# A change to a kernel

A Trainium2 kernel in raw Bass. Each change is traced through the code before it is run; then its result is given, and at the end why.

## The inputs

From the reference program:

~~~python
D_MODEL = 1024
BATCH = 1
SEQ = 512
DEPTH = 2
N_HEADS = 16
HEAD_DIM = 64
ATTN_WIDTH = N_HEADS * HEAD_DIM
DILATED_PATTERNS = ((128, 1), (512, 4), (2048, 16))
N_GROUPS = len(DILATED_PATTERNS)
FOX_Q_BLOCK = 128
ROT_DIM = HEAD_DIM // 4
ROPE_THETA = 500000.0
D_FF = -(-8 * D_MODEL // (3 * 256)) * 256
RMS_EPS = 1e-6
NEG_INF = -1e30
N_MIXERS = 2
N_A_LAYERS = (DEPTH + 1) // 2
N_B_LAYERS = DEPTH // 2
N_LRU = (DEPTH + 1) // 2
N_RET = DEPTH // 2
D_RNN = 3 * D_MODEL // 2
N_GATE_BLOCKS = 16
BLOCK_W = D_RNN // N_GATE_BLOCKS
CONV_W = 4
C_RG = 8.0
RET_HEADS = D_MODEL // 256
QK_HEAD = 256
V_HEAD = 2 * QK_HEAD
QK_DIM = RET_HEADS * QK_HEAD
V_DIM = RET_HEADS * V_HEAD
CHUNK = 128
ROPE_BASE = 10000.0
GN_EPS = 1e-5
_drawn_inputs = setup_inputs
def setup_inputs(seed=0):
    out = dict(first_inputs(seed))
    for name, value in second_inputs(seed + 1).items():
        if name != "x":
            out[name + "_2"] = value
    return out
def setup_inputs(seed=0):
    import zlib
    import numpy as np
    out = dict(_drawn_inputs(seed))
    spreads = {}
    factors = {'a_norm': 3.685, 'b_norm': 3.298, 'lru_b_a_2': 8.0, 'lru_b_x_2': 7.492}
    for name, (base, spread) in spreads.items():
        noise = np.random.default_rng([zlib.crc32(name.encode()), seed]).standard_normal(out[name].shape)
        drawn = base * np.exp(spread * noise) if base else spread * noise
        out[name] = __import__('jax').numpy.asarray(drawn.astype(out[name].dtype))
    for name, factor in factors.items():
        out[name] = (out[name] * factor).astype(out[name].dtype)
    return out
~~~

## The kernel

This version passes the check below. Parts that the changes do not touch are left out, as marked.

~~~python
from contextlib import ExitStack
import numpy as np
import concourse.bass as bass
from concourse import mybir
F32 = mybir.dt.float32
F32R = mybir.dt.float32r
ALU = mybir.AluOpType
ACT = mybir.ActivationFunctionType
AX = mybir.AxisListType
P = 128
T = 512
TB = T // P
D = 1024
DT = D // P
NH = 16
HD = 64
FT = 22
LT = 12
# ... lines 19 to 22 left out
RING = 5
UNIT = 8 * P
# ... lines 25 to 32 left out
VEC = {}
# ... lines 34 to 37 left out
    VEC[_name] = _n
    _n += _count
NVEC = _n
# ... lines 41 to 43 left out
GATE_BLOCKS = [(0, 0), (1, 0), (0, 1), (1, 1), (2, 1), (1, 2), (2, 2)]
def program(nc, ws, x, vec, cst, sel, turn_a, turn_r, decay, post1, out):
    with ExitStack() as ctx:
        def sem(name):
            return ctx.enter_context(nc.semaphore(name))
        top = [nc.sbuf_base + (-nc.sbuf_base) % 512]
# ... lines 50 to 62 left out
        WL = sb("WL", [P, RING, UNIT], F32R, at=ring_at)
        WH = sb("WH", [P, RING, UNIT], F32R)
        VC = sb("VC", [P, NVEC])
# ... lines 66 to 86 left out
        A_Q = a("A_Q", [P, 2, 4, T])
        keys_at = a.at
        A_K = a("A_K", [P, 2, 4, T])
# ... lines 90 to 143 left out
        gates = nc.dram_tensor("gates", (NH, T), F32, kind="Internal").ap()
        a = Arena()
        conv_at = a.at
        CH = a("CH", [P, LT, T], F32R)
        CL = a("CL", [P, LT, T], F32R)
# ... lines 149 to 151 left out
        L_R, L_I, L_A = [], [], []
# ... lines 153 to 184 left out
        PS = ctx.enter_context(nc.psum_tensor("PS", [P, 8, 512], F32))
        ident = CST[:, IDENT:IDENT + P]
        ones = CST[:, ONES:ONES + P]
        landed = [sem(f"landed{i}") for i in range(RING)]
        hi_ready = sem("hi_ready")
        lo_ready = sem("lo_ready")
        unit_used = sem("unit_used")
# ... lines 192 to 212 left out
        xr_ready, xc_ready, conv_step, ch_ready, cl_ready = (
            sem("xr_ready"), sem("xc_ready"), sem("conv_step"), sem("ch_ready"), sem("cl_ready"))
        lg_ready, lsg_ready, lgs_ready = sem("lg_ready"), sem("lsg_ready"), sem("lgs_ready")
        ls_step, ls_exp, ls_ready = sem("ls_step"), sem("ls_exp"), sem("ls_ready")
        sig_done, ae_done, q_done, sqrt_done, xs_done, ix_done, bt_done, h_done, y_done = (
            sem("sig_done"), sem("ae_done"), sem("q_done"), sem("sqrt_done"), sem("xs_done"), sem("ix_done"),
            sem("bt_done"), sem("h_done"), sem("y_done"))
# ... lines 220 to 280 left out
        first = [("merge", 0, t, j) for t in range(4) for j in range(3)]
# ... lines 282 to 285 left out
        def last(kind, *rest):
# ... lines 287 to 336 left out
        PROJECTED = [("q", 0, 0), ("q", 0, 1), ("f", 0, 0), ("k", 0, 0), ("k", 0, 1)] + [("v", 0, j) for j in range(4)]
# ... lines 338 to 391 left out
        z_step, gate_done, sq_gain, fin_done = sem("z_step"), sem("gate_done"), sem("sq_gain"), sem("fin_done")
# ... lines 393 to 437 left out
        def at_l(name, j, i):
            return U["L"] + L_ORDER.index((name, j, i))
# ... lines 440 to 442 left out
        block = ctx.enter_context(nc.Block())
        @block.sync
        def _(sp):
# ... lines 446 to 451 left out
            for u in range(UNITS):
# ... lines 453 to 457 left out
                if u >= RING:
                    sp.wait_ge(unit_used, u - RING + 1)
                parts = source(u)
                for i, part in enumerate(parts):
# ... lines 462 to 464 left out
                    sp.dma_start(slot, part).then_inc(landed[u % RING], 16)
# ... lines 466 to 472 left out
        def _(pe):
            def unit(u, kpair, hi, lo, bank, first, last, stationary, ready=None, free=None):
                s = u % RING
                pe.wait_ge(lo_ready, u + 1)
# ... lines 477 to 479 left out
                for kk, o in order:
# ... lines 481 to 485 left out
                    if stationary:
                        cols = slice(kk * T + o * P, kk * T + (o + 1) * P)
                        pairs = [(WH[:, s, cols], hi[:, k, :]), (WH[:, s, cols], lo[:, k, :]),
                                 (WL[:, s, cols], hi[:, k, :])]
                    else:
                        cols = slice(kk * T, (kk + 1) * T)
# ... lines 492 to 496 left out
                mm.then_inc(unit_used, 1)
# ... lines 498 to 528 left out
            def weight_rows(s, kk, o, hi, lo, k, bank, first, last):
                cols = slice(256 * kk + o * P, 256 * kk + (o + 1) * P)
# ... lines 531 to 533 left out
            def pair_unit(u, k0, hi, lo, bank, first, last, ready=None, every=2):
                pe.wait_ge(lo_ready, u + 1)
                for kk in range(4):
# ... lines 537 to 540 left out
                    if kk == 3:
                        mm.then_inc(unit_used, 1)
                    if kk % every == every - 1:
                        yield
            def value_unit(u, j, g, half, first, last):
                cols = WH[:, u % RING, :], WL[:, u % RING, :]
                for kk in range(2):
                    wh, wl = (c[:, kk * T:(kk + 1) * T] for c in cols)
                    for o in (2 * half, 2 * half + 1):
                        xh = token_block(XH[:, 2 * j + kk, :], g, o)
                        xl = token_block(XL[:, 2 * j + kk, :], g, o)
                        pe.matmul(PS[:, o, :], xh, wh, start=first and kk == 0, stop=False)
                        pe.matmul(PS[:, o, :], xh, wl, start=False, stop=False)
                        mm = pe.matmul(PS[:, o, :], xl, wh, start=False, stop=last and kk == 1)
                return mm
            def projected(m):
                u, g = U["A"] + 12 * m, A_BODIES[m][1]
                for n in range(4):
                    if m == 0 and n == 3:
                        pe.wait_ge(rb_var, 1)
                    elif m and n >= 2:
                        pe.wait_ge(rot_sh, 8 * m + 2 * n - 2)
                    elif m:
                        pe.wait_ge(v_ready, 4 * m - 2 + 2 * n)
                    elif n:
# ... lines 566 to 569 left out
                for j, half in ((0, 0), (1, 0), (0, 1), (1, 1), (2, 0), (2, 1), (3, 0), (3, 1)):
                    pe.wait_ge(lo_ready, u + 8 + j + 1)
                    if j == 0 and half:
                        pe.wait_ge(rot_sh, 8 * m + 8 if m else 4)
                    elif j == 0:
                        pe.wait_ge(rot_sh, 8 * m + 6 if m else 2)
                    mm = value_unit(u + 8 + j, j, g, half, j == 0, j == 3)
                    if half:
                        mm.then_inc(unit_used, 1)
                    elif j == 3:
                        mm.then_inc(v_half, 1)
                    yield
            def attend(e):
# ... lines 583 to 585 left out
                if kind == "scores":
# ... lines 587 to 591 left out
                    for qb, kbs, c in segs:
                        for h in range(2):
                            rows = slice(HD * h, HD * h + HD)
                            mm = pe.matmul(PS[:, bank + h, c:c + P * len(kbs)], A_Q[rows, m % 2, pair, qb * P:(qb + 1) * P],
                                           A_K[rows, m % 2, pair, kbs[0] * P:(kbs[-1] + 1) * P], start=True, stop=True)
                    mm.then_inc(front_done, 1)
                elif kind == "turned":
# ... lines 599 to 606 left out
                elif kind == "values":
# ... lines 608 to 614 left out
                    for qb, kbs, c in segs:
                        for j, kb in enumerate(kbs):
                            for h in range(2):
                                col = HD * (2 * pair + h)
                                mm = pe.matmul(PS[HD * h:HD * h + HD, O_BANK, qb * P:(qb + 1) * P],
                                               A_V[:, kb, col:col + HD], A_PT[:, h, c + j * P:c + (j + 1) * P],
                                               start=j == 0, stop=j == len(kbs) - 1)
                    mm.then_inc(pv_done, 1)
                elif kind == "weights":
# ... lines 624 to 630 left out
                elif kind == "turn":
# ... lines 632 to 635 left out
                elif kind == "merge" and ENTRIES[e][1]:
# ... lines 637 to 639 left out
                    pe.wait_ge(front_used, FRONT[ENTRIES.index(("turn", half))] + 1)
# ... lines 641 to 666 left out
            for q in range(4):
# ... lines 668 to 672 left out
                pe.wait_ge(lo_ready, u + 1)
                for kk in range(2):
                    k = 2 * (q % 2) + kk
                    x_ready(1)(4 + k)
                    for o in range(4):
                        cols = slice(kk * T + o * P, kk * T + (o + 1) * P)
# ... lines 679 to 681 left out
                        pe.matmul(bank, WH[:, u % RING, cols], A_YH[:, k, :], start=k == 0, stop=False)
                        pe.matmul(bank, WH[:, u % RING, cols], A_YL[:, k, :], start=False, stop=False)
                        mm = pe.matmul(bank, WL[:, u % RING, cols], A_YH[:, k, :], start=False, stop=k == 3)
                        if kk == 1 and o == 3:
                            mm.then_inc(unit_used, 1)
# ... lines 687 to 693 left out
            def swiglu(layer, v, s):
                f, dn = U[f"F{layer}"], U[f"D{layer}"]
                first = 4 * layer
                for j in range(11):
# ... lines 698 to 700 left out
                    group(f + 4 * j, 4, XH, XL, first if j % 2 == 0 else 4 - first, ready=x_ready(v),
                          between=None if j else {3: lambda: statistics(s, 7 - first)},
# ... lines 703 to 707 left out
                for d in range(2):
                    if d:
                        pe.wait_ge(u_ready, 11 * layer + 11)
                    group(dn + 11 * d, 11, HH, HL, first if d else 4 - first, ready=hidden)
# ... lines 712 to 719 left out
            pe.wait_ge(lo_ready, u + 3)
            pe.wait_ge(r_done, 19)
            s = (u + 2) % RING
            for k in range(DT):
                cols = slice(k * P, (k + 1) * P)
                pe.matmul(PS[:, 6, :], WH[:, s, cols], XH[:, k, :], start=k == 0, stop=False)
                pe.matmul(PS[:, 6, :], WH[:, s, cols], XL[:, k, :], start=False, stop=False)
                mm = pe.matmul(PS[:, 6, :], WL[:, s, cols], XH[:, k, :], start=False, stop=k == DT - 1)
            mm.then_inc(unit_used, 1)
# ... lines 729 to 737 left out
            def forget_values(half, banks, steps):
                first = U["BF"] + PROJECTED.index(("v", half, 0))
                for j in range(4):
                    u = first + j
                    pe.wait_ge(lo_ready, u + 1)
                    for pair in range(2):
                        if j == 0 and half:
                            pe.wait_ge(bq_ready, 10 + 2 * pair)
                        for kk in range(2):
                            k = 2 * j + kk
                            for o in (2 * pair, 2 * pair + 1):
                                bank = PS[:, banks[o], :]
                                xh, xl = XH[:, k, o * P:(o + 1) * P], XL[:, k, o * P:(o + 1) * P]
                                wh, wl = (w[:, u % RING, kk * T:(kk + 1) * T] for w in (WH, WL))
# ... lines 752 to 756 left out
                            if kk == 1 and pair == 1:
                                mm.then_inc(unit_used, 1)
# ... lines 759 to 763 left out
            for j, _ in enumerate(forget_values(0, (0, 1, 6, 7), False)):
# ... lines 765 to 770 left out
            def forget_projected():
                for i, (name, c, j) in enumerate(PROJECTED[9:]):
                    u = U["BF"] + 9 + i
                    if name == "v":
                        if j == 0:
                            yield from forget_values(1, (0, 1, 2, 3), True)
                        continue
# ... lines 778 to 782 left out
                    elif j == 0:
# ... lines 784 to 789 left out
                for d in range(2):
# ... lines 791 to 797 left out
                    pe.wait_ge(lo_ready, u + 3)
                    for i in range(2):
                        for kk in range(2):
                            ready(4 + kk)
                            for o in range(2):
                                cols = slice(kk * T + 256 * i + o * P, kk * T + 256 * i + (o + 1) * P)
                                hi, lo = B_OH[:, 4 + kk, :], B_OL[:, 4 + kk, :]
                                bank, s = PS[:, 2 * i + o, :], (u + 2) % RING
                                pe.matmul(bank, WH[:, s, cols], hi, start=False, stop=False)
                                pe.matmul(bank, WH[:, s, cols], lo, start=False, stop=False)
                                mm = pe.matmul(bank, WL[:, s, cols], hi, start=False, stop=kk == 1)
                            if kk == 1 and i == 1:
                                mm.then_inc(unit_used, 1)
                            elif kk == 1:
                                mm.then_inc(o_half, 1)
                            yield
            def forget(entry):
                kind, n = entry[0], entry[1]
                p, qb = divmod(n, 4)
                if kind == "scores":
# ... lines 818 to 823 left out
                    for h in range(2):
                        rows = slice(HD * h, HD * h + HD)
                        mm = pe.matmul(PS[:, S_BANK + h, 0:P * (qb + 1)], B_Q[rows, tile, qb * P:(qb + 1) * P],
                                       B_K[rows, tile, 0:P * (qb + 1)], start=True, stop=True)
                    mm.then_inc(s_done, 1)
                elif kind == "turned":
# ... lines 830 to 837 left out
                elif kind == "values":
# ... lines 839 to 843 left out
                    for j in range(qb + 1):
                        for h in range(2):
                            col = HD * (2 * (p % 4) + h)
                            mm = pe.matmul(PS[HD * h:HD * h + HD, O_BANK, qb * P:(qb + 1) * P],
                                           B_V[:, p // 4, j, col:col + HD], B_PT[:, h, j * P:(j + 1) * P],
# ... lines 849 to 871 left out
            def first_product(j):
                def free(o):
                    if j == 1 and o == 2:
                        pe.wait_ge(rb_var, 6)
                    if j == 2 and o == 0:
                        pe.wait_ge(xr_ready, 4)
                group(at_l("x", j, 0), 4, XH, XL, 4 * (j % 2), ready=None if j else x_ready(6),
                      between=None if j else {3: two_norms}, free=free)
            def gate_product(j, a, b):
                if a == 0:
                    if j:
                        pe.wait_ge(lg_ready, 4 * j)
                    else:
                        pe.wait_ge(xr_ready, 12)
                for i in range(a, b):
                    unit(at_l("g", j, i), i, XH, XL, 0, i == 0, i == 3, True)
            def block_products(j):
                pe.wait_ge(ch_ready, 3 * j + 3)
                pe.wait_ge(cl_ready, 3 * j + 3)
                if j:
# ... lines 892 to 914 stand in the diff
            gate_product(0, 0, 4)
            block_products(1)
            gate_product(1, 0, 2)
            block_products(2)
            gate_product(1, 2, 4)
            block_products(3)
            gate_product(2, 0, 4)
            pe.wait_ge(sig_done, 24)
            def recurrent(k):
                pe.wait_ge(ch_ready, LT + k + 1)
                pe.wait_ge(cl_ready, LT + k + 1)
            def by_tile(b, units, k0, hi, lo, bank, first, last):
                for i, u in enumerate(units):
                    if b == 0:
                        pe.wait_ge(lo_ready, u + 1)
                    for kk in range(2):
                        k = k0 + 2 * i + kk
                        xh, xl = stationary_x(hi, k, b), stationary_x(lo, k, b)
                        wh, wl = (w[:, u % RING, kk * T:(kk + 1) * T] for w in (WH, WL))
                        yield k
                        ends = last and i == len(units) - 1 and kk == 1
                        pe.matmul(PS[:, bank + b, :], xh, wh, start=first and i == 0 and kk == 0, stop=False)
                        pe.matmul(PS[:, bank + b, :], xh, wl, start=False, stop=False)
                        mm = pe.matmul(PS[:, bank + b, :], xl, wh, start=False, stop=ends)
                    if b == TB - 1:
                        mm.then_inc(unit_used, 1)
                    elif ends and hi is CH:
# ... lines 942 to 948 left out
            def gate_tile(b, units, k0, first, last):
                for k in by_tile(b, units, k0, XH, XL, 0, first, last):
                    pe.wait_ge(xt_hi, 8 * b + k + 1)
                    pe.wait_ge(xt_lo, 8 * b + k + 1)
            for j in range(4):
                unit(U["LO"] + j, j, CH, CL, 4, j == 0, False, False, recurrent)
            pe.wait_ge(lg_ready, 12)
            for j in range(3):
                unit(U["LO"] + 4 + j, j, CH, CL, 0, j == 0, False, False)
            for j in range(4, 6):
                unit(U["LO"] + 3 + j, j, CH, CL, 4, False, j == 5, False, recurrent)
            for b in range(TB):
                for _ in by_tile(b, [U["LO"] + 9 + i for i in range(3)], 6, CH, CL, 0, False, True):
# ... lines 962 to 986 left out
            def last_values(u, bank):
                s = u % RING
                pe.wait_ge(lo_ready, u + 1)
                for o in range(TB):
                    for kk in range(2):
                        xh, xl = stationary_x(XH, 6 + kk, o), stationary_x(XL, 6 + kk, o)
                        wh, wl = (w[:, s, kk * T:(kk + 1) * T] for w in (WH, WL))
# ... lines 994 to 998 left out
                mm.then_inc(unit_used, 1)
# ... lines 1000 to 1050 left out
            for b in range(TB):
                for j in range(4, 8):
                    u = U["RO"] + 8 + j
                    if b == 0:
                        pe.wait_ge(lo_ready, u + 1)
                    for kk in range(2):
                        yh, yl = (y[:, 2 * j + kk, b * P:(b + 1) * P] for y in (YH, YL))
                        wh, wl = (w[:, u % RING, kk * T:(kk + 1) * T] for w in (WH, WL))
# ... lines 1059 to 1062 left out
        @block.scalar
        def _(act):
            halved = [0]
            def split(end):
                for u in range(halved[0], min(end, UNITS)):
                    s = u % RING
                    act.wait_ge(landed[s], LANDED[u])
                    nc.scalar.activation(WH[:, s, :], WR[:, s, :], ACT.Copy).then_inc(hi_ready, 1)
                halved[0] = max(halved[0], end)
            def build_x(v, version, gain, before, ks=range(DT)):
                for k in ks:
                    act.wait_ge(r_done, 8 * version + k + 1)
                    if k == ks[0]:
                        act.wait_ge(unit_used, before)
                    nc.scalar.activation(XH[:, k, :], R[:, k, :], ACT.Copy,
                                         scale=VC[:, VEC[gain] + k:VEC[gain] + k + 1]).then_inc(x_hi, 1)
# ... lines 1079 to 1081 left out
            act.dma_start(VC[:, :], vec).then_inc(vec_in, 16)
            act.wait_ge(vec_in, 16)
            nc.scalar.activation(RB[:, T:T + 4], VC[:, 0:4], ACT.Copy).then_inc(act_warm, 1)
            def attend(e):
                if ENTRIES[e][0] == "scores":
                    _, m, i = ENTRIES[e]
                    pair, segs, n = item(m, i)
                    for h in range(2):
                        act.wait_ge(nm_ready, 2 * n + h + 1)
                        for qb, kbs, c in segs:
                            w = slice(c, c + P * len(kbs))
                            x = nc.scalar.activation(A_P[:, n % 2, h, w], A_P[:, n % 2, h, w], ACT.Exp,
                                                     bias=stat(m, 0, 2 * pair + h, qb),
                                                     accum_out=stat(m, 1, 2 * pair + h, qb))
                        x.then_inc(p_ready, 1)
                elif ENTRIES[e][0] == "turned" and ENTRIES[e][3] == 1:
# ... lines 1098 to 1104 left out
                elif ENTRIES[e][0] == "values" and ENTRIES[e][1] == 5:
# ... lines 1106 to 1112 left out
                elif ENTRIES[e][0] == "weights":
                    act.wait_ge(w_diff, 2 * ENTRIES[e][1] + 2)
                    nc.scalar.activation(A_W, A_W, ACT.Exp).then_inc(w_exp, 1)
                elif ENTRIES[e] == ("turn", 0):
# ... lines 1117 to 1120 left out
                elif ENTRIES[e][0] == "fetch":
# ... lines 1122 to 1128 left out
                    for h in range(2):
                        act.dma_start(A_WB[k % 3][HD * h:HD * h + HD, :],
                                      weight_rows_out[row + h, :].partition_broadcast(HD)).then_inc(row_in[k % 3], 16)
                elif ENTRIES[e][0] == "turn":
                    act.wait_ge(front_done, FRONT[e] + 1)
                    nc.scalar.activation(A_WH[:, :], PS[:, BANK[e], :], ACT.Copy).then_inc(st_hi, 1)
                elif ENTRIES[e][0] == "low":
# ... lines 1136 to 1138 left out
            def x_high(ks):
                for k in ks:
                    act.wait_ge(x_turned, k + 1)
                    nc.scalar.activation(XH[:, k, :], PS[:, 2 + k % 6, :], ACT.Copy,
                                         scale=VC[:, VEC["a_norm"] + k:VEC["a_norm"] + k + 1]).then_inc(x_hi, 1)
# ... lines 1144 to 1163 left out
            for m in range(6):
                u = U["A"] + 12 * m
                for i in range(24):
# ... lines 1167 to 1178 left out
                    if i >= 22:
# ... lines 1180 to 1184 left out
                        else:
                            act.wait_ge(unit_used, u + 12)
# ... lines 1187 to 1189 left out
                    if m == 5 and i == 22:
                        act.wait_ge(unit_used, u + 10)
# ... lines 1192 to 1195 left out
            for i in range(24):
                split(ao + (i // 4 if i < 16 else i // 2 - 4) + 4)
                if i == 5:
                    act.wait_ge(qk_ready, 48)
                    for g in range(3):
                        nc.scalar.activation(A_SEL[:, g, :].rearrange("p (h j) -> p h j", h=8),
                                             CST[:, IDENT + 32 * g:IDENT + 32 * g + 8].unsqueeze(2)
                                             .to_broadcast([P, 8, HD]), ACT.Copy).then_inc(sel_ready, 1)
# ... lines 1204 to 1208 left out
            def swiglu(layer, s):
# ... lines 1210 to 1212 left out
                for j in range(11):
# ... lines 1214 to 1218 left out
                    nc.scalar.activation(F_S[:, :, :], F_G[:, :, :], ACT.Sigmoid).then_inc(sg_ready, 1)
# ... lines 1220 to 1235 left out
            act.dma_start(gates, B_NC[:, :]).then_inc(gate_out, 16)
            split(bf + 11)
            def gate(p):
                act.dma_start(B_CB[:, 2 * (p % 2):2 * (p % 2) + 2, :], gates[2 * p:2 * p + 2, :].partition_broadcast(P))\
# ... lines 1240 to 1243 left out
            def forget_values(half, banks, pair):
# ... lines 1245 to 1247 left out
                else:
                    act.wait_ge(unit_used, bf + PROJECTED.index(("v", half, 3)) + 1)
                for o in (2 * pair, 2 * pair + 1):
                    nc.scalar.activation(B_V[:, half, o, :], PS[:, banks[o], :], ACT.Copy, scale=rstd_col(0, o))\
                        .then_inc(v_ready, 1)
            def forget(entry):
                kind, n = entry[0], entry[1]
                p, qb = divmod(n, 4)
                if kind == "scores":
                    for h in range(2):
                        act.wait_ge(nm_ready, B_FROM + 2 * n + h + 1)
                        tile = B_P[:, n % 3, h, 0:P * (qb + 1)]
                        nc.scalar.activation(tile, tile, ACT.Exp, bias=B_NM[:, n % 3, h:h + 1],
                                             accum_out=B_DEN[:, n % 3, h:h + 1]).then_inc(p_ready, 1)
                elif kind == "gate":
                    gate(n)
                elif kind == "turned" and entry[2] == 1:
# ... lines 1265 to 1269 left out
                elif kind == "values" and qb == 3:
# ... lines 1271 to 1287 left out
            for k in range(DT):
# ... lines 1289 to 1291 left out
                if k == 0:
                    act.wait_ge(unit_used, U["F1"] + 44)
                nc.scalar.activation(XH[:, k, :], R[:, k, :], ACT.Copy, scale=GV[:, 1, k:k + 1]).then_inc(x_hi, 1)
                if k % 4 == 3:
                    for n in range(k - 3, k + 1):
                        if n >= 4:
                            act.wait_ge(sq_sum, 28 + 2 * max(n - 4, 1))
                        c = VEC["final"] + n
                        nc.scalar.activation(L_SG[:, n % 4, :], R[:, n, :], ACT.Square, scale=VC[:, c:c + 1])\
                            .then_inc(sq_gain, 1)
            split(U["L"] + 8)
            act.wait_ge(rb_var, 6)
            nc.scalar.activation(RB[:, 0:T], RB[:, 0:T], ACT.Sqrt).then_inc(rb_std, 1)
            nc.scalar.activation(L_X[:, 0, :], L_X[:, 0, :], ACT.Sqrt).then_inc(rb_std, 1)
            act.wait_ge(ls_step, 1)
            nc.scalar.activation(L_S[:, 1, :], L_S[:, 0, :], ACT.Exp, scale=-1.0).then_inc(ls_exp, 1)
            def last_tap(c):
                act.wait_ge(xr_ready, c + 1)
                if c >= 4:
                    act.wait_ge(cl_ready, c - 3)
                nc.scalar.activation(L_XC[:, c % 4, :], L_XR[:, c % 4, 3:T + 3], ACT.Identity,
                                     scale=VC[:, VEC["conv3"] + c:VEC["conv3"] + c + 1],
                                     bias=VC[:, VEC["conv_b"] + c:VEC["conv_b"] + c + 1]).then_inc(xc_ready, 1)
            def conv_high(c):
# ... lines 1316 to 1337 stand in the diff
                r, a = L_R[j % 2], L_A[j % 2]
                for o in range(3):
                    c = 3 * j + o
                    nc.scalar.activation(a[:, o, :], r[:, o, :], ACT.Exp, scale=L_S[:, 5, c:c + 1]).then_inc(ae_done, 1)
                act.wait_ge(ae_done, 6 * j + 3)
                for o in range(3):
                    c = 3 * j + o
                    nc.scalar.activation(r[:, o, :], r[:, o, :], ACT.Tanh, scale=L_S[:, 7, c:c + 1]).then_inc(ae_done, 1)
            def decay_squares(j):
                act.wait_ge(ae_done, 6 * j + 3)
                act.wait_ge(ix_done, j + 1)
                nc.scalar.activation(L_W[:, 3 * j:3 * j + 3, :], L_A[j % 2][:, :, :], ACT.Square).then_inc(e_done, 1)
            def energy_root(j):
                tiles = L_W[:, 3 * j:3 * j + 3, :]
                act.wait_ge(q_done, j + 1)
                nc.scalar.activation(tiles, tiles, ACT.Sqrt).then_inc(sqrt_done, 1)
            def out_sigmoids(j):
                for o in range(4):
# ... lines 1356 to 1358 left out
                    nc.scalar.activation(L_SG[:, o, :], L_G[:, o, :], ACT.Sigmoid).then_inc(lsg_ready, 1)
            def recurrent_high(j):
                act.wait_ge(y_done, j + 1)
                for c in range(4 * j, 4 * j + 4):
                    nc.scalar.activation(CH[:, c, :], L_W[:, c, :], ACT.Copy).then_inc(ch_ready, 1)
# ... lines 1364 to 1368 left out
                    split(u + 4 * j + 9 + o)
                    conv_high(4 * j + o)
            split(u + 17)
            last_tap(8)
            gate_sigmoids(0, 0, 2)
            last_tap(9)
            gate_sigmoids(0, 2, 3)
            last_tap(10)
            gate_sigmoids(0, 3, 4)
            last_tap(11)
            split(u + 18)
            conv_high(8)
            gate_sigmoids(0, 4, 6)
            conv_high(9)
            decays(0)
            conv_high(10)
            conv_high(11)
# ... lines 1386 to 1391 stand in the diff
            split(u + 22)
            out_sigmoids(0)
            split(u + 24)
            decays(1)
            decay_squares(1)
            split(u + 25)
            energy_root(1)
            gate_sigmoids(2, 0, 3)
            split(u + 26)
            gate_sigmoids(2, 3, 6)
            split(u + 28)
            decays(2)
            recurrent_high(0)
            decay_squares(2)
            split(u + 29)
            gate_sigmoids(3)
            out_sigmoids(1)
# ... lines 1409 to 1421 left out
            act.wait_ge(unit_used, U["LO"] + 9)
# ... lines 1423 to 1428 left out
            def mixed_normal(b):
                if b < TB - 1:
                    act.wait_ge(lo_done, b + 1)
                else:
                    act.wait_ge(unit_used, U["LO"] + 12)
# ... lines 1434 to 1444 left out
            def tile_high(b):
                for k in range(DT):
                    act.wait_ge(lo_added, 8 * b + k + 1)
                    c = VEC["pre1"] + k
                    nc.scalar.activation(XH[:, k, b * P:(b + 1) * P], R[:, k, b * P:(b + 1) * P], ACT.Copy,
                                         scale=VC[:, c:c + 1]).then_inc(xt_hi, 1)
# ... lines 1451 to 1479 left out
            for h in range(RH):
# ... lines 1481 to 1486 left out
                if h:
                    outputs_high(h - 1)
                    split(u + 12)
                    act.wait_ge(unit_used, u + 8)
# ... lines 1491 to 1496 left out
                for b in range(TB):
# ... lines 1498 to 1501 left out
                    nc.scalar.activation(R_SG[:, b % 2, :], PS[:, gates_at + b, :], ACT.Sigmoid,
# ... lines 1503 to 1506 left out
                for b in range(TB):
                    if b < TB - 1:
                        act.wait_ge(rv_done, 3 * h + b + 1)
                    else:
                        act.wait_ge(unit_used, u + 12)
# ... lines 1512 to 1518 left out
                for b in range(TB):
                    if 4 * h + b >= 2:
                        act.wait_ge(ry_ready, 4 * h + b - 1)
                    nc.scalar.activation(R_SG[:, b % 2, :], PS[:, own + b, :], ACT.Identity,
                                         scale=R_ST[:, 12 + b:13 + b], bias=R_ST[:, 16 + b:17 + b])\
# ... lines 1524 to 1529 left out
            for d in range(2):
                if d == 0:
                    act.wait_ge(unit_used, U["RO"] + 8)
# ... lines 1533 to 1543 left out
        @block.gpsimd
        def _(pool):
            def squares(s, src, ready, i=None, before=None):
                i = s if i is None else i
                before = 8 * i if before is None else before
                for k in range(DT):
                    ready(k)
                    if k == 0:
# ... lines 1552 to 1554 left out
                        continue
# ... lines 1556 to 1586 left out
            def rotate(m, n):
                r, g = 8 * m + n, A_BODIES[m][1]
                dst = by_step((A_Q if n < 4 else A_K)[:, m % 2, n % 4, :], g)
# ... lines 1590 to 1593 left out
                nc.gpsimd.tensor_tensor(dst, dst, steps_of(A_SH[:, r % 2, :], g), ALU.add).then_inc(qk_ready, 1)
# ... lines 1595 to 1624 left out
            for g in range(B_STEPS):
                for entry in B_SPOT.get(g, ()):
# ... lines 1627 to 1634 left out
                    elif entry[0] == "mask":
# ... lines 1636 to 1665 left out
        @block.vector
        def _(dve):
            tt, stt, ts = nc.vector.tensor_tensor, nc.vector.scalar_tensor_tensor, nc.vector.tensor_scalar
            lowered = [0]
            def split(end):
                for u in range(lowered[0], min(end, UNITS)):
                    s = u % RING
                    dve.wait_ge(hi_ready, u + 1)
                    tt(WL[:, s, :], WR[:, s, :], WH[:, s, :].bitcast(F32), ALU.subtract).then_inc(lo_ready, 1)
                lowered[0] = max(lowered[0], end)
            def x_low(v, gain, k):
                dve.wait_ge(x_hi, 8 * v + k + 1)
                dve.wait_ge(r_done, 8 * VERSION[v] + k + 1)
                stt(XL[:, k, :], R[:, k, :], VC[:, VEC[gain] + k:VEC[gain] + k + 1], XH[:, k, :].bitcast(F32),
# ... lines 1680 to 1691 left out
            def add_out(v, gain, end, unit_step, late=False, banks=(0, 4)):
                for d in range(2):
# ... lines 1694 to 1697 left out
                    dve.wait_ge(unit_used, end[d])
                    for k in range(4 * d, 4 * d + 4):
                        r_inc(tt(R[:, k, :], R[:, k, :], PS[:, banks[d] + k % 4, :], ALU.add))
# ... lines 1701 to 1707 left out
            final, pre0 = VC[:, VEC["final"]:VEC["final"] + DT], VC[:, VEC["pre0"]:VEC["pre0"] + DT]
            tt(GV[:, 0, :], final, final, ALU.mult).then_inc(gv_ready, 1)
            tt(GV[:, 1, :], final, pre0, ALU.mult).then_inc(gv_ready, 1)
            for k in range(DT):
                dve.wait_ge(x_hi, k + 1)
                c = VEC["a_norm"] + k
                stt(XL[:, k, :], PS[:, 2 + k % 6, :], VC[:, c:c + 1], XH[:, k, :].bitcast(F32), ALU.mult, ALU.subtract)\
# ... lines 1715 to 1733 left out
            def weigh(half):
# ... lines 1735 to 1741 left out
                if half:
                    dve.wait_ge(front_done, FRONT[ENTRIES.index(("weights", 1))] + 1)
# ... lines 1744 to 1761 left out
            def attend(e):
                kind, bank = ENTRIES[e][0], BANK[e]
                if kind == "scores":
# ... lines 1765 to 1768 left out
                    blocks = slice(segs[0][0], segs[-1][0] + 1)
# ... lines 1770 to 1837 left out
            def turn(m, n):
                r = 8 * m + n
                dve.wait_ge(unit_used, U["A"] + 12 * m + 2 * (n // 2) + 2)
# ... lines 1841 to 1844 left out
                dst = by_step((A_Q if n < 4 else A_K)[:, m % 2, n % 4, :], g)
                tt(dst, steps_of(tile, g), steps_of(A_COS[:, :], g), ALU.mult).then_inc(rot_a, 1)
# ... lines 1847 to 1878 left out
            for i in range(24):
# ... lines 1880 to 1884 left out
                if i % 4 == 3 and i < 16:
                    q = i // 4
                    dve.wait_ge(unit_used, ao + q + 1)
# ... lines 1888 to 1896 left out
            for d in range(2):
                split(ao + 8 + 2 * d + 2)
                dve.wait_ge(unit_used, ao + 6 + 2 * d)
# ... lines 1900 to 1904 left out
            def swiglu(layer, s):
                f, dn = U[f"F{layer}"], U[f"D{layer}"]
                first = 4 * layer
# ... lines 1908 to 1911 left out
                def low(j):
                    dve.wait_ge(hh_ready, 11 * layer + j + 1)
                    tt(HL[:, 2 * j:2 * j + 2, :], F_U[:, :, :], HH[:, 2 * j:2 * j + 2, :].bitcast(F32),
                       ALU.subtract).then_inc(hl_ready, 1)
                for j in range(11):
# ... lines 1917 to 1923 left out
                    dve.wait_ge(unit_used, u + 4)
# ... lines 1925 to 1938 left out
            def scaled(name, c, i):
                first = bf + PROJECTED.index((name, c, 1)) + 1
                dve.wait_ge(unit_used, first)
# ... lines 1942 to 1944 left out
            dve.wait_ge(unit_used, bf + 3)
# ... lines 1946 to 1949 left out
            ts(B_Z[:, :], B_Z[:, :], VC[0:NH, VEC["b_f"]:VEC["b_f"] + 1], None, ALU.add).then_inc(lf_step, 1)
# ... lines 1951 to 2023 left out
            for g in range(B_STEPS):
# ... lines 2025 to 2029 left out
                if g in (73, 75, 85, 87):
                    q = (g - 73) // 12 * 2 + (g - 73) // 2 % 2
                    if q % 2:
                        dve.wait_ge(unit_used, bo + 3 * (q // 2) + 3)
# ... lines 2034 to 2038 left out
            for d in range(2):
                split(bo + 8 + 2 * d + 2)
                dve.wait_ge(unit_used, bo + 7 + d)
# ... lines 2042 to 2052 left out
            for d in range(2):
                split(dn + (26 if d else 15))
                dve.wait_ge(unit_used, dn + 11 * (d + 1))
# ... lines 2056 to 2093 left out
            def first_inputs(j):
                dve.wait_ge(unit_used, at_l("x", j, 3) + 1)
# ... lines 2096 to 2109 left out
            def conv_low(c):
                dve.wait_ge(ch_ready, c + 1)
                tt(CL[:, c, :], L_XC[:, c % 4, :], CH[:, c, :].bitcast(F32), ALU.subtract).then_inc(cl_ready, 1)
            def out_inputs(j):
                dve.wait_ge(unit_used, at_l("g", j, 3) + 1)
# ... lines 2115 to 2118 left out
            def gated_inputs(j):
                tiles, i = slice(3 * j, 3 * j + 3), L_I[j % 2]
                dve.wait_ge(unit_used, at_l("gates", j, 1) + 1)
                dve.wait_ge(cl_ready, 3 * j + 3)
                tt(L_W[:, tiles, :], CH[:, tiles, :].bitcast(F32), CL[:, tiles, :].bitcast(F32), ALU.add).then_inc(xs_done, 1)
                dve.wait_ge(xs_done, j + 1)
                dve.wait_ge(sig_done, 6 * j + 6)
                tt(i[:, :, :], i[:, :, :], L_W[:, tiles, :], ALU.mult).then_inc(ix_done, 1)
            def energy(j):
# ... lines 2128 to 2130 left out
                stt(tiles, tiles, 1.0, L_R[j % 2][:, :, :], ALU.add, ALU.mult).then_inc(q_done, 1)
            def recur(j):
# ... lines 2133 to 2136 left out
                for o in range(3):
                    nc.vector.tensor_tensor_scan(L_H[:, 3 * j + o, :], a[:, o, :], b[:, o, :], 0.0, ALU.mult, ALU.add)\
                        .then_inc(h_done, 1)
            def outputs(j):
                tiles = slice(4 * j, 4 * j + 4)
                dve.wait_ge(h_done, 4 * j + 4)
                dve.wait_ge(lgs_ready, 4 * j + 4)
                tt(L_W[:, tiles, :], L_H[:, tiles, :], L_G[:, :, :], ALU.mult).then_inc(y_done, 1)
            def outputs_lows(j):
                for c in range(4 * j, 4 * j + 4):
                    dve.wait_ge(ch_ready, LT + c + 1)
                    tt(CL[:, c, :], L_W[:, c, :], CH[:, c, :].bitcast(F32), ALU.subtract).then_inc(cl_ready, 1)
# ... lines 2149 to 2206 left out
            def mixed_added(b):
                cols = slice(b * P, (b + 1) * P)
# ... lines 2209 to 2211 left out
                for k in range(DT):
                    c = VEC["post0"] + k
                    stt(R[:, k, cols], PS[:, b + 4 * (k // 4), (k % 4) * P:(k % 4 + 1) * P], VC[:, c:c + 1],
                        R[:, k, cols], ALU.mult, ALU.add).then_inc(lo_added, 1)
            def tile_low(b):
                cols = slice(b * P, (b + 1) * P)
# ... lines 2218 to 2268 left out
            for h in range(RH):
# ... lines 2270 to 2285 left out
                if h:
# ... lines 2287 to 2289 left out
                    dve.wait_ge(unit_used, u + 4)
# ... lines 2291 to 2293 left out
                else:
# ... lines 2295 to 2297 left out
                    dve.wait_ge(unit_used, u + 8)
# ... lines 2299 to 2383 left out
def units(w):
    k, n = w.shape
    return w.reshape(k // 256, 2, P, n // 512, 512).transpose(3, 0, 2, 1, 4).reshape(-1, P, UNIT)
def kernel(**inputs):
# ... lines 2388 to 2400 left out
    gates = np.zeros((4, 2, P, UNIT), f32)
    for j in range(4):
        for which, name in enumerate(("lru_w_a_2", "lru_w_x_2")):
# ... lines 2404 to 2443 left out
~~~

## The check

Each version is built for the chip and then run in the instruction-level simulator with its race detector on. The run must end, and the outputs must be finite and agree with the reference within bounds. A version can fail by a data race, a semaphore race, a deadlock, NaN or inf, wrong values, a read of memory that it has not written, or a refusal by the build. The simulator fills memory that was never written with NaN and refuses most reads of bytes that still belong to an earlier tile. The race detector takes semaphore waits and drains, with what follows from them, as order. Queue order serves between TensorE's matmuls and transposes, except in the row-tile case below; on another engine it does not order a compute instruction's write after an earlier compute instruction's read, whatever the distance. It also counts as data races, when nothing orders them, two engines on one PSUM bank and 32-partition quadrant, reads included; two matmuls from different row tiles of one tiling mode into one bank and quadrant; and two Pool instructions in which different Q7 cores both read or both write the same 16 partitions, the cores being counted from each operand's start partition. A wait on an engine's compute instruction covers its earlier compute instructions. Most reads of SBUF or PSUM bytes last written under another tensor's name are refused, padding included.

## Change 1, to the kernel above

~~~diff
--- before.py
+++ after.py
@@ -892,23 +892,42 @@
                     pe.wait_ge(sig_done, 6 * j)
                 else:
                     pe.wait_ge(xr_ready, 8)
-                for which in range(2):
-                    u = at_l("gates", j, which)
-                    s = u % RING
-                    pe.wait_ge(lo_ready, u + 1)
-                    for o in range(3):
-                        q = 3 * which + o
-                        if q >= 4:
-                            pe.wait_ge(sig_done, 6 * j + q - 3)
-                        blocks = [(n, i) for n, (i, oo) in enumerate(GATE_BLOCKS) if oo == o]
-                        for n, i in blocks:
-                            cols = slice(n * P, (n + 1) * P)
-                            b = PS[:, 4 + q % 4, :]
-                            pe.matmul(b, WH[:, s, cols], CH[:, 3 * j + i, :], start=n == blocks[0][0], stop=False)
-                            pe.matmul(b, WH[:, s, cols], CL[:, 3 * j + i, :], start=False, stop=False)
-                            mm = pe.matmul(b, WL[:, s, cols], CH[:, 3 * j + i, :], start=False,
-                                           stop=n == blocks[-1][0])
-                        mm.then_inc(unit_used if o == 2 else gate_done, 1)
+                units = [at_l("gates", j, which) for which in range(2)]
+                UPPER, LOWER = slice(0, HD), slice(HD, P)
+                banks = {(0, 0): 4, (0, 2): 5, (0, 1): 6, (1, 1): 7, (1, 0): 4, (1, 2): 5}
+                def partial(which, block, rows, first, last):
+                    (i, o), s = GATE_BLOCKS[block], units[which] % RING
+                    cols, b = slice(block * P, (block + 1) * P), PS[:, banks[which, o], :]
+                    weights, inputs = (WH, WH, WL), (CH, CL, CH)
+                    return [lambda n=n: pe.matmul(b, weights[n][rows, s, cols], inputs[n][rows, 3 * j + i, :],
+                                                  start=first and n == 0, stop=last and n == 2) for n in range(3)]
+                def whole(which, o):
+                    block = GATE_BLOCKS.index((o, o))
+                    for one in partial(which, block, slice(0, P), True, False):
+                        mm = one()
+                    return mm
+                def side_by_side(upper, lower, last):
+                    for top, low in zip(partial(*upper, UPPER, False, last[0]), partial(*lower, LOWER, False, last[1])):
+                        top()
+                        mm = low()
+                    return mm
+                to_0, to_2 = GATE_BLOCKS.index((1, 0)), GATE_BLOCKS.index((1, 2))
+                from_2, from_0 = GATE_BLOCKS.index((2, 1)), GATE_BLOCKS.index((0, 1))
+                pe.wait_ge(lo_ready, units[0] + 1)
+                whole(0, 0)
+                whole(0, 2)
+                whole(0, 1)
+                pe.wait_ge(lo_ready, units[1] + 1)
+                whole(1, 1)
+                side_by_side((0, from_2), (1, from_0), (False, False)).then_inc(gate_done, 1)
+                side_by_side((0, to_0), (0, to_2), (True, True)).then_inc(gate_done, 1)
+                pe.wait_ge(gate_done, 2 * j + 1)
+                side_by_side((1, from_2), (0, from_0), (True, True)).then_inc(unit_used, 1)
+                pe.wait_ge(sig_done, 6 * j + 1)
+                whole(1, 0)
+                pe.wait_ge(sig_done, 6 * j + 2)
+                whole(1, 2)
+                side_by_side((1, to_0), (1, to_2), (True, True)).then_inc(unit_used, 1)
             for j in range(3):
                 first_product(j)
             block_products(0)
@@ -1316,22 +1335,23 @@
                 act.wait_ge(conv_step, 3 * c + 3)
                 nc.scalar.activation(CH[:, c, :], L_XC[:, c % 4, :], ACT.Copy).then_inc(ch_ready, 1)
             def gate_sigmoids(j, first=0, last=6):
-                for which, (dst, bias) in enumerate(((L_R[j % 2], "b_a"), (L_I[j % 2], "b_x"))):
-                    for o in range(3):
-                        q = 3 * which + o
-                        if not first <= q < last:
-                            continue
-                        if o == 2:
-                            act.wait_ge(unit_used, at_l("gates", j, which) + 1)
-                        else:
-                            act.wait_ge(gate_done, 4 * j + 2 * which + o + 1)
-                        if j == 1 and q == 0:
-                            act.wait_ge(cl_ready, LT)
-                        if j >= 2 and q == 0:
-                            act.wait_ge(h_done, 3 * (j - 1))
-                        c = VEC[bias] + 3 * j + o
-                        nc.scalar.activation(dst[:, o, :], PS[:, 4 + q % 4, :], ACT.Sigmoid, bias=VC[:, c:c + 1])\
-                            .then_inc(sig_done, 1)
+                r, i = (L_R[j % 2], "b_a"), (L_I[j % 2], "b_x")
+                for q, ((dst, bias), o, bank) in enumerate(((r, 0, 4), (r, 2, 5), (r, 1, 6), (i, 1, 7), (i, 0, 4), (i, 2, 5))):
+                    if not first <= q < last:
+                        continue
+                    if q == 0:
+                        act.wait_ge(gate_done, 2 * j + 2)
+                    elif q == 2:
+                        act.wait_ge(unit_used, at_l("gates", j, 0) + 1)
+                    elif q == 4:
+                        act.wait_ge(unit_used, at_l("gates", j, 1) + 1)
+                    if j == 1 and q == 0:
+                        act.wait_ge(cl_ready, LT)
+                    if j >= 2 and q == 0:
+                        act.wait_ge(h_done, 3 * (j - 1))
+                    c = VEC[bias] + 3 * j + o
+                    nc.scalar.activation(dst[:, o, :], PS[:, bank, :], ACT.Sigmoid, bias=VC[:, c:c + 1])\
+                        .then_inc(sig_done, 1)
             def decays(j):
                 act.wait_ge(ls_ready, 2)
                 act.wait_ge(sig_done, 6 * j + 3)
@@ -1386,6 +1406,7 @@
             decay_squares(0)
             split(u + 19)
             energy_root(0)
+            split(u + 20)
             gate_sigmoids(1, 0, 3)
             split(u + 21)
             gate_sigmoids(1, 3, 6)
~~~

### Trace

1. Inventory of the diff.
- PE `block_products`: the loop over `which`, `o` becomes `whole` (K=128) and `side_by_side` (two K=64 row slices) over WH, WL, CH, CL. PSUM banks 4 to 7 are remapped by `banks`. `gate_done` rises 2 per block and `unit_used` still rises 2.
- ACT `gate_sigmoids`: reads go in the order r0, r2, r1, i1, i0, i2 from banks 4, 5, 6, 7, 4, 5, with new waits.
- ACT schedule: `split(u + 20)` is added before `gate_sigmoids(1, 0, 3)`.

2. Do the half slices drop any weights? A gate block is 1536/16 = 96 wide, so three 128-tiles hold blocks 0-95, 96-191, 192-287 and 288-383. Pair (1,0) takes input rows 128-191, local 0-63, so UPPER. Pair (1,2) takes rows 192-255, local 64-127, so LOWER. Pair (2,1) takes rows 256-287, local 0-31, so UPPER. Pair (0,1) takes rows 96-127, so LOWER. In the calls, `from_2` and `to_0` are always the upper argument and `from_0` and `to_2` the lower. The other halves are zero for block-diagonal weights. The packing lines are left out, but the seven pairs of `GATE_BLOCKS` match this geometry.

3. Is each output sum complete? Output 0 gets (0,0) and (1,0). Output 1 gets (1,1), (2,1) and (0,1). Output 2 gets (2,2) and (1,2). For which=0 these are `whole(0,0)` with the second pair's top; `whole(0,1)` with the first pair's top and the third pair's low; `whole(0,2)` with the second pair's low. For which=1: `whole(1,1)`, the first pair's low and the third pair's top; then the fourth pair finishes outputs 0 and 2. Each term has its three hi/lo products.

4. Accumulation flags. `whole` passes first=True, so `start` holds only at n=0. It covers 128 output partitions of its own bank, and every later partial passes False. Banks 4, 5, 6 and 7 each hold one open group at a time, so no `start` clears another group's bits. `stop` comes on the last partial of each bank: pair 2 for 4 and 5, pair 3 for 6 and 7, pair 4 for the reused 4 and 5.

5. Do row tiles collide? Pair 1 is upper in bank 6, lower in 7. Pair 2 is upper in 4, lower in 5. Pair 3 is upper in 7, lower in 6, which swaps tiles relative to pair 1. The Trainium skill's PSUM page says two row tiles of one mode may not write one bank and quadrant together. Before pair 3 stands `pe.wait_ge(gate_done, 2 * j + 1)`. The increment sits on pair 1's last low matmul. Before block j the count is 2j, so 2j+1 needs pair 1. The TensorE page states that matmuls complete in program order, so pair 1's tops are covered too. Pair 2's increment can only come later.

6. Could pair 2 or pair 4 collide? Banks 4 and 5 keep upper and lower respectively in both. Pair 1 of block j+1 is upper in 6 where pair 3 of block j was lower. Between them stands `pe.wait_ge(sig_done, 6 * j)`, and those sigmoids read banks 6 and 7 after the pair 3 increment. Ordered. A `whole` uses the 128-row mode, not another row tile of the 64-row mode, so queue order serves.

7. Readers against writers. ACT q=0 waits `gate_done` 2j+2, which is pair 2, so bank 4 is final; q=1 reads bank 5 under the same wait. PE meanwhile writes 6 and 7. q=2 waits `unit_used` for gates (j,0), raised by pair 3's last low; q=3 reads bank 7 later on ACT, covered by that same wait because pair 3's tops precede its last low. `whole(1,0)` overwrites bank 4 only after `sig_done` 6j+1, and `whole(1,2)` overwrites bank 5 after 6j+2. q=4 waits for unit (j,1), pair 4; q=5 follows. For j=0: gate_done 2, sig_done 1 and 2. For j=3: gate_done 8, sig_done 19 and 20, ending at 24, the value waited next.

8. Is a ring slot released early? The first `unit_used` is pair 3, whose low is `(0, from_0)`, the last reader of units[0]. Pair 3's top reads units[1], released by pair 4. Increment order between the units is unchanged.

9. Other waits by count. `decays` waits sig_done 6j+3 and reads `L_R`; the first three sigmoids are r0, r2, r1, so all of `L_R` is there. `gated_inputs` waits 6j+6. The biases are `b_a` for r and `b_x` for i with `3 * j + o`. Buffer reuse waits at q=0 are kept. Printed code has no other `gate_done` wait; hidden ones cannot be judged.

10. Deadlock: PE now needs both gate units lowered before q=0. From the PE calls, the order is x at 0-11, gates 12,13, g0 14-17, gates 18,19, g1 20,21, gates 22,23, g1 24,25, gates 26,27. `L_ORDER` is not printed, but the splits fit this.
- j=0: ACT has reached `split(u + 17)` before q=0; unit 13 is high.
- j=1: q=0 needs `lo_ready` u+20. The old `split(u + 19)` would not reach unit 19; the added `split(u + 20)` does. Landing unit 19 needs `unit_used` 15, that is unit 14, which gate_product 0 releases without sigmoids of j=1.
- j=2: `split(u + 25)` covers unit 23. j=3: `split(u + 28)` covers unit 27, whose load needs unit 22 released by pair 3 of j=2, which waits on no ACT sigmoid of that block.

11. Ring waits of later splits: `split(u + 18)` needs unit_used 13, pair 3 of j=0, which needs no sigmoid. `split(u + 19)` needs 14, pair 4, which needs sig_done 2; those come earlier on ACT. `split(u + 24)` needs 19, pair 3 of j=1; `split(u + 25)` needs 20, after sigmoids of j=1. No cycle. The DVE schedule is left out; a cycle would come if DVE awaited a q=0 to q=2 sigmoid, or ACT work after it, before lowering the second gate unit. Printed `gated_inputs` awaits all six sigmoids and unit (j,1), so it already required that lowering first.

12. Operand legality. Slices start at partitions 0 and 64, 64 rows in both operands, and outputs span 128 partitions within one 512-column bank. `scores` already uses K=64 at both starts with M=128. F32R in a 64-row tile is new among printed lines; the Trainium skill does not say it is refused. Names: `units` shadows the module function only locally, the lambda binds n, and no new memory is taken.

13. Weighing. The riskiest access is pair 3 writing banks 7 and 6 from swapped row tiles, closed by `pe.wait_ge(gate_done, 2 * j + 1)`. The second is the earlier need of unit 19, closed by `split(u + 20)`. The remaining doubts are the unseen DVE order and the F32R row tile. The forecast is a pass.

Verdict before the run: it passes the check (chance of passing: 82 in 100).

### Result

The version passed the check. It also gave the right result on a Trainium2 chip.

## Why change 1 passed

A near version deadlocked:

~~~text
DeadlockException: Deadlock detected!
simulate(): machine quiescent with 63 timeline(s) still parked — deadlock:
  core 0 I-10612: parked on SemWait { wait: SyncWait { sync_type: semaphore, id: 106, ant_name: Some("lo_ready"), wait_mode: sem_ge_imm, wait_value: Some(265), wait_reg: None }, receive_overhead_ns: 29 }
  core 0 I-106
~~~

From that version to this one:

~~~diff
--- before.py
+++ after.py
@@ -1407,4 +1407,5 @@
             split(u + 19)
             energy_root(0)
+            split(u + 20)
             gate_sigmoids(1, 0, 3)
             split(u + 21)
~~~

The change interleaves both gate units of a block, so the easiest break is ACT asking for a sigmoid before it has split the second unit. For j=1 the first sigmoid waits `gate_done, 2 * j + 2`, that is 4. PE reaches that count only after `pe.wait_ge(lo_ready, units[1] + 1)`, and by PE's order units[1] is unit 19 of the L phase. The lows on DVE wait for `hi_ready`, which ACT raises in `split`. `split(u + 19)` stops after unit 18; the added `split(u + 20)` covers unit 19.

The near version lacks only that line. Its message shows an instruction parked on `lo_ready` at 265. Likely this is PE's wait for units[1] of block 1, with ACT parked on `gate_done`; the engine is not named. In the old code the first three sigmoids needed only the first gate unit, so `split(u + 19)` was enough.

The new split adds no cycle: loading unit 19 needs 15 L units used, that is up to unit 14, which `gate_product(0, 0, 4)` releases.

The other risk is the swapped row tiles in banks 6 and 7. `pe.wait_ge(gate_done, 2 * j + 1)` orders pair 1 before pair 3, by the check's row-tile rule and the Trainium skill's PSUM page.

The trace in hindsight. The forecast was right. Step 10 decided it: it named the earlier need of unit 19 and `split(u + 20)` as the line that meets it, which the near version's deadlock confirms. Step 5 closed the row-tile conflict. Steps 10 and 11 rested on left-out lines: `L_ORDER`, the ACT definition of `u` and the DVE schedule. Step 2 rested on the unseen weight packing. The pass settles the DVE order, the packing and the agreement of the unit order in the simulator. The build and the correct chip run settle that F32R operands in a 64-row slice, left open in step 12, are accepted and give the right result.

To carry over. When matmuls of two weight units are interleaved so that the first result also waits for the second unit, recount for every trip how far the splitting engine has gone before it waits for that result. When row halves swap PSUM banks, find the semaphore wait or explicit drain between the two row tiles.
